# A change to a kernel

A Trainium2 kernel in Tile. Each change is traced through the code before it is run; then its result is given, and at the end why.

## The inputs

From the reference program:

~~~python
D_MODEL = 1024
BATCH = 1
SEQ = 256
DEPTH = 2
N_MIXERS = 2
N_CONV_LAYERS = (DEPTH + 1) // 2
N_ATTN_LAYERS = DEPTH // 2
N_HEADS = 16
HEAD_DIM = D_MODEL // N_HEADS
MOBA_BLOCK = 256
MOBA_TOP_K = 3
Q_CHUNK = 64
CONV_WIDTH = 31
D_FF = 4 * D_MODEL
N_MOD = 6
EPS = 1e-6
kernel_name = "hybrid_conv_moba_adaln_trunk"
_drawn_inputs = setup_inputs
def setup_inputs(seed: int = 0) -> dict:
    key = jax.random.key(seed)
    ks = iter(jax.random.split(key, 32))
    nrm = lambda shape, s: jax.random.normal(next(ks), shape, jnp.float32) * s
    D = D_MODEL
    return {
        "x": nrm((BATCH, SEQ, D), 1.0),
        "c": nrm((BATCH, D), 1.0),
        "ada_w": nrm((DEPTH, D, N_MOD * D), 0.5 * D ** -0.5),
        "ada_b": nrm((DEPTH, N_MOD * D), 0.02),
        "mix_norm_g": 1.0 + nrm((DEPTH, D), 0.1),
        "mlp_norm_g": 1.0 + nrm((DEPTH, D), 0.1),
        "conv_w_in": nrm((N_CONV_LAYERS, D, 2 * D), D ** -0.5),
        "conv_b_in": nrm((N_CONV_LAYERS, 2 * D), 0.02),
        "conv_dw": nrm((N_CONV_LAYERS, CONV_WIDTH, D), CONV_WIDTH ** -0.5),
        "conv_dw_b": nrm((N_CONV_LAYERS, D), 0.02),
        "conv_ln_g": 1.0 + nrm((N_CONV_LAYERS, D), 0.1),
        "conv_ln_b": nrm((N_CONV_LAYERS, D), 0.02),
        "conv_w_out": nrm((N_CONV_LAYERS, D, D), D ** -0.5),
        "conv_b_out": nrm((N_CONV_LAYERS, D), 0.02),
        "attn_w_qkv": nrm((N_ATTN_LAYERS, D, 3 * D), D ** -0.5),
        "attn_q_norm_g": 1.0 + nrm((N_ATTN_LAYERS, HEAD_DIM), 0.1),
        "attn_k_norm_g": 1.0 + nrm((N_ATTN_LAYERS, HEAD_DIM), 0.1),
        "attn_w_o": nrm((N_ATTN_LAYERS, D, D), D ** -0.5),
        "mlp_w1": nrm((DEPTH, D, D_FF), D ** -0.5),
        "mlp_w2": nrm((DEPTH, D_FF, D), D_FF ** -0.5),
    }
def setup_inputs(seed=0):
    import zlib
    import numpy as np
    out = dict(_drawn_inputs(seed))
    spreads = {}
    factors = {'conv_b_in': 8.0,
     'conv_dw_b': 7.632,
     'conv_ln_b': 8.0,
     'conv_b_out': 8.0,
     'attn_q_norm_g': 8.0,
     'attn_k_norm_g': 6.435}
    for name, (base, spread) in spreads.items():
        noise = np.random.default_rng([zlib.crc32(name.encode()), seed]).standard_normal(out[name].shape)
        drawn = base * np.exp(spread * noise) if base else spread * noise
        out[name] = __import__('jax').numpy.asarray(drawn.astype(out[name].dtype))
    for name, factor in factors.items():
        out[name] = (out[name] * factor).astype(out[name].dtype)
    return out
~~~

## The kernel

This version passes the check below. Parts that the changes do not touch are left out, as marked.

~~~python
from contextlib import ExitStack
import concourse.bass as bass
import concourse.tile as tile
from concourse import mybir
from concourse.masks import make_identity
from concourse._compat import with_exitstack
F32 = mybir.dt.float32
F32R = mybir.dt.float32r
I32 = mybir.dt.int32
AF = mybir.ActivationFunctionType
OP = mybir.AluOpType
AX = mybir.AxisListType
P = 128
S = 256
D = 1024
KT = D // P
FF = 4096
H = 16
DH = 64
TAPS = 31
EPS = 1e-6
NE = S + 2
PE_CONV = (4, 5, 6, 7, 2, 3)
DVE_CONV = (0, 1)
@with_exitstack
def trunk(ctx, tc, x, c, ada_w, ada_b, mix_g, mlp_g, w_in, b_in, dw, dw_b, ln_g, ln_b, w_out, b_out,
          w_qkv, qn_g, kn_g, w_o, w1, w2, out):
    nc = tc.nc
    sy, act, dve, pool, pe = nc.sync, nc.scalar, nc.vector, nc.gpsimd, nc.tensor
    ctx.enter_context(tc.manual_schedule(engines={mybir.EngineType.PE}))
    const = ctx.enter_context(tc.tile_pool(name="const", bufs=1))
    wp = ctx.enter_context(tc.tile_pool(name="wp", bufs=3))
    work = ctx.enter_context(tc.tile_pool(name="work", bufs=3))
# ... lines 34 to 40 stand in the diff
        return axp.tile([P, 512], F32, name=name, tag="a1", bufs=1)
    def mm_bank(name):
        return mmp.tile([P, 512], F32, name=name, tag="mm")
    clock = [0]
    later = []
    def at(d, f):
        later.append((clock[0] + d, f))
    def tick():
        clock[0] += 1
        due = [x for x in later if x[0] <= clock[0]]
        later[:] = [x for x in later if x[0] > clock[0]]
        for _, f in sorted(due, key=lambda x: x[0]):
            f()
    def drain():
        while later:
            tick()
    cctx = ExitStack()
    cp = cctx.enter_context(tc.tile_pool(name="conv", bufs=1))
    sctx = ExitStack()
    sp = sctx.enter_context(tc.tile_pool(name="start", bufs=1))
    ident = const.tile([P, P], F32, name="ident")
    make_identity(nc, ident)
# ... lines 63 to 65 left out
    def stage(name, parts, eng):
        rows = sp.tile([P, P], F32, name=name + "r")
# ... lines 68 to 77 left out
    def stage_t(name, rows):
        n = rows.shape[0]
        ps = aux("vt")
        pe.transpose(ps[:, :n], rows, ident[:n, :n])
        cols[name] = const.tile([P, n], F32, name=name)
        dve.tensor_copy(cols[name], ps[:, :n])
    def V(name, i=0, n=1):
        t, at_ = VEC[name]
        return cols[t][:, at_ + i:at_ + i + n]
    rows_a = stage("va", [("c", v128(c), 8)], sy)
    xt = sp.tile([P, 2, D], F32, name="xt", tag="xt")
    for t in range(2):
        sy.dma_start(xt[:, t], x[0, t * P:(t + 1) * P, :])
    warm = small.tile([P, 1], F32, name="warm")
    dve.memset(warm, 0.0)
    act.activation(warm, warm, AF.Sigmoid)
    rows_b = stage("vb", [("mix", v128(mix_g), 16), ("adab", v128(ada_b), 96)], act)
# ... lines 95 to 100 stand in the diff
    ones4 = const.tile([P, P], F32, name="ones4")
    pool.memset(ones4, 1.0 / 512)
    ones1 = const.tile([P, 1], F32, name="ones1")
    pool.memset(ones1, 1.0)
    onesD = const.tile([P, 1], F32, name="onesD")
    pool.memset(onesD, 1.0 / D)
    hsel = const.tile([P, 32], F32, name="hsel")
# ... lines 108 to 110 left out
    xT = const.tile([P, KT, S], F32, name="xT")
    xh = const.tile([P, KT, NE], F32R, name="xh")
    xl = const.tile([P, KT, NE], F32R, name="xl")
    pool.memset(xh[:, :, S:].bitcast(F32), 0.0)
    pool.memset(xl[:, :, S:].bitcast(F32), 0.0)
    rs_ext = const.tile([P, NE], F32, name="rs_ext")
    pool.memset(rs_ext, 1.0)
    mod = const.tile([P, 2, 6, KT], F32, name="mod")
    gm = const.tile([P, 2, 2, KT], F32, name="gm")
    sel4 = const.tile([P, 4], F32, name="sel4")
    sel = const.tile([P, 32], F32, name="sel")
    def rsqrt(v, n):
# ... lines 123 to 125 left out
        dve.tensor_scalar(i, v.bitcast(I32), 1, None, op0=OP.logical_shift_right)
        dve.tensor_scalar(y.bitcast(I32), i, -1.0, float(0x5F3759DF), op0=OP.mult, op1=OP.add)
        for _ in range(3):
            dve.tensor_mul(t, y, y)
            dve.scalar_tensor_tensor(t, t, -0.5, v, op0=OP.mult, op1=OP.mult)
            dve.scalar_tensor_tensor(y, t, 1.5, y, op0=OP.add, op1=OP.mult)
        return y
    def raw():
        return wp.tile([P, 2048], F32, name="raw", bufs=5)
    def load(src):
        r = raw()
        sy.dma_start(r, src)
        return r
    def split(r, pool_kt=3, parts=1):
        wh = wp.tile([P, 2048], F32R, name="wh")
        wl = wp.tile([P, 2048], F32R, name="wl")
        n = 2048 // parts
        for a in range(0, 2048, n):
            act.copy(wh[:, a:a + n], r[:, a:a + n])
            m = a + n - 256 * pool_kt
            dve.tensor_sub(wl[:, a:m], r[:, a:m], wh[:, a:m].bitcast(F32))
            if pool_kt:
                pool.tensor_tensor(wl[:, m:a + n], r[:, m:a + n], wh[:, m:a + n].bitcast(F32), op=OP.subtract)
        return wh, wl
    def kmajor(src):
        return src.rearrange("(k p) n -> p k n", p=P)
    def mm3(ps, wh, wl, ah, al, start, stop, **kw):
        pe.matmul(ps, wh, ah, start=start, stop=False, **kw)
        pe.matmul(ps, wh, al, start=False, stop=False, **kw)
        pe.matmul(ps, wl, ah, start=False, stop=stop, **kw)
    def ada_store(l, v, i0, n, ps):
# ... lines 157 to 163 left out
        if v in (1, 4):
            g = V("mix" if v == 1 else "mlp", 8 * l + i0, n)
            dve.scalar_tensor_tensor(gm[:, l, v // 4, i0:i0 + n], m, 1.0, g, op0=OP.add, op1=OP.mult)
    def ada_q(l, v, q, r):
        r = r.rearrange("p (k n) -> p k n", k=KT)
        ps = aux("ada")
        for k in range(KT):
            g = k % 4
            pe.matmul(ps[32 * g:32 * g + 32, 0:256], cond[:, k, :], r[:, k, :], start=(k < 4), stop=(k >= 4),
                      tile_position=(0, 32 * g), skip_group_check=True)
        rs = work.tile([P, 256], F32, name="ada_s", bufs=2)
        act.copy(rs, ps[:, :256])
        def fin():
            pc = aux("adac")
            for i in range(2):
                pe.matmul(pc[:, i:i + 1], rs[:, i * P:(i + 1) * P], ones1, start=True, stop=True)
            ada_store(l, v, 2 * q, 2, pc[:, :2])
        return fin
    def gemv4(ps, vec32, r, first, last):
        for g in range(4):
            pe.matmul(ps[32 * g:32 * g + 32, 0:256], vec32, r[:, 256 * g:256 * g + 256], start=first, stop=last,
                      tile_position=(0, 32 * g), skip_group_check=True)
    def gemv4_copy(ps):
        rs = work.tile([P, 256], F32, name="ada_s", bufs=2)
        act.copy(rs, ps[:, :256])
        return rs
    def gemv4_cols(rs):
        pc = aux("adac")
        for i in range(2):
            pe.matmul(pc[:, 4 * i:4 * i + 4], rs[:, i * P:(i + 1) * P], sel4, start=True, stop=True)
        return pc[:, :8].rearrange("p (i g) -> p g i", i=2)
# ... lines 195 to 204 stand in the diff
        if kp == 3:
            rs = gemv4_copy(ada_ps[l, v])
            return lambda: ada_store(l, v, 0, KT, gemv4_cols(rs))
    def ada_dve(l, v, kp):
        r = ada_load(l, v, kp)
        if kp == 0:
            ada_ps[l, v] = work.tile([P, D], F32, name="ada_a", bufs=2)
        for c0 in (0, 512):
            a = ada_ps[l, v][:, c0:c0 + 512]
            for j in range(2):
                k = 2 * kp + j
                w = r[:, 1024 * j + c0:1024 * j + c0 + 512]
                if k == 0:
                    dve.tensor_scalar(a, w, cond[:, k, 0:1], None, op0=OP.mult)
                else:
                    dve.scalar_tensor_tensor(a, w, cond[:, k, 0:1], a, op0=OP.mult, op1=OP.add)
        def fin():
            pc = aux("adac")
            for i in range(KT):
                pe.matmul(pc[:, i:i + 1], ada_ps[l, v][:, i * P:(i + 1) * P], ones1, start=True, stop=True)
# ... lines 225 to 236 stand in the diff
        dve.tensor_scalar(v0, ssq, 1.0 / D, EPS, op0=OP.mult, op1=OP.add)
        r0 = rsqrt(v0, 2)
        for i in range(0, KT, 2):
            ps = aux("xtp")
            for j in range(2):
# ... lines 242 to 291 stand in the diff
        for q in range(8):
            for g in range(4):
                pe.matmul(ps[32 * g:32 * g + 32, :S], W[:, g, q, :], G[:, g, 4 * q:4 * q + S],
                          start=(q == 0), stop=(q == 7), tile_position=(0, 32 * g))
        act.activation(vT[:, i, :], ps[:, :S], AF.Identity, bias=V("dw_b", i))
    def conv_dve(i):
        u, v = UT[i], vT[:, i, :]
        dve.tensor_scalar(v, u[:, 0:S], dwT[:, i, 0:1], V("dw_b", i), op0=OP.mult, op1=OP.add)
        for t in range(1, TAPS):
            dve.scalar_tensor_tensor(v, u[:, t:t + S], dwT[:, i, t:t + 1], v, op0=OP.mult, op1=OP.add)
    def load_q(v, q):
        return load(kmajor(ada_w[0, :, v * D + q * 256:v * D + (q + 1) * 256]))
    def load_in(kp, hf):
        r = sp.tile([P, 2048], F32, name="keep", bufs=4) if hf == 0 else raw()
        for j in range(2):
            sy.dma_start(r[:, 1024 * j:1024 * j + 1024].rearrange("p (a n) -> p a n", a=2),
# ... lines 308 to 310 left out
    def put_h1(i):
        g = gm[:, 0, 0, i:i + 1]
        act.activation(xh[:, i, :S], xnT[:, i, :], AF.Copy, scale=g)
        dve.scalar_tensor_tensor(xl[:, i, :S], xnT[:, i, :], g, xh[:, i, :S].bitcast(F32), op0=OP.mult, op1=OP.subtract)
    def put_h2(i):
        h = sp.tile([P, S], F32, name="h", bufs=3)
        dve.tensor_scalar(h, xnT[:, i, :], gm[:, 0, 0, i:i + 1], mod[:, 0, 0, i:i + 1], op0=OP.mult, op1=OP.add)
        act.copy(xh[:, i, :S], h)
        dve.tensor_sub(xl[:, i, :S], h, xh[:, i, :S].bitcast(F32))
    def in_mm(kp, wh, wl, outs):
        ns = (0, 4, 1, 5, 2, 6, 3, 7)
        order = [(n, j) for n in ns for j in range(2)] if kp == 3 else [(n, j) for j in range(2) for n in ns]
        for m, (n, j) in enumerate(order):
            i = 2 * kp + j
            o = 1024 * j + n * P
            mm3(outs[n], wh[:, o:o + P], wl[:, o:o + P], xh[:, i, :S], xl[:, i, :S],
                start=(i == 0 and n % 2 == 0), stop=(i == KT - 1), skip_group_check=True)
            if m % 4 == 3:
                tick()
    banks = [mm_bank("ci") for _ in range(4)]
    half = [b[:, j * S:(j + 1) * S] for b in banks for j in range(2)]
# ... lines 332 to 338 stand in the diff
    dve.tensor_add(sel, sel, ident[:, 64:96])
    dve.tensor_add(sel, sel, ident[:, 96:128])
    for i in range(KT):
        dve.tensor_mul(xnT[:, i, :], xT[:, i, :], r0ps[:, :S])
        if i < 2:
            put_h1(i)
    def scale_h(q):
        fin = ada_q(0, 1, q, rq[1, q])
        def go():
            fin()
# ... lines 349 to 363 stand in the diff
        if kp < 3:
            rq[1, kp + 1] = load_q(1, kp + 1)
            keep.append(load_in(kp + 1, 0))
        else:
            rq[0, 0] = load_q(0, 0)
        wh, wl = split(keep[kp], 0 if kp < 2 else 3, 2 if kp < 2 else 1)
        if kp < 3:
            scale_h(kp + 1)
        in_mm(kp, wh, wl, half)
        if kp == 0:
            rows_c = stage("vc", [("b_in", v128(b_in), 16), ("dw_b", v128(dw_b), 8), ("ln_g", v128(ln_g), 8),
                                  ("ln_b", v128(ln_b), 8), ("b_out", v128(b_out), 8), ("mlp", v128(mlp_g), 16),
                                  ("qn", qn_g, 1), ("kn", kn_g, 1)], pool)
            lw = conv_loads()
    ev = sp.tile([P, 8, S], F32, name="ev", tag="xt")
    for b in range(4):
        (act.copy if b % 2 else dve.tensor_copy)(ev[:, 2 * b:2 * b + 2, :].rearrange("p a b -> p (a b)"), banks[b])
    banks = [mm_bank("ci") for _ in range(4)]
    half2 = [b[:, j * S:(j + 1) * S] for b in banks for j in range(2)]
# ... lines 383 to 389 stand in the diff
            rq[0, kp + 1] = load_q(0, kp + 1)
        wh, wl = split(r)
# ... lines 392 to 422 stand in the diff
    for n, i in enumerate(order[:4]):
# ... lines 424 to 443 stand in the diff
    dve.tensor_mul(vv[:, 4:6], vv[:, 0:2], vv[:, 0:2])
    dve.tensor_sub(vv[:, 6:8], vv[:, 2:4], vv[:, 4:6])
    rl = rsqrt(vv[:, 6:8], 2)
# ... lines 447 to 453 stand in the diff
    yh = lp.tile([P, KT, S], F32R, name="yh")
    yl = lp.tile([P, KT, S], F32R, name="yl")
    for i in range(KT):
        dve.tensor_sub(vT[:, i, :], vT[:, i, :], rps[:, :S])
        dve.tensor_mul(vT[:, i, :], vT[:, i, :], rps[:, S:])
        act.activation(vT[:, i, :], vT[:, i, :], AF.Silu, bias=V("ln_b", i), scale=V("ln_g", i))
        dve.tensor_copy(yh[:, i, :], vT[:, i, :])
        dve.tensor_sub(yl[:, i, :], vT[:, i, :], yh[:, i, :].bitcast(F32))
    gqk = const.tile([P, 1], F32, name="gqk")
    dve.scalar_tensor_tensor(gqk, V("qn"), DH ** -0.5, V("kn"), op0=OP.mult, op1=OP.mult)
    gb = const.tile([P, KT], F32, name="gb")
    dve.tensor_mul(gb, mod[:, 0, 2, :], V("b_out", 0, 8))
    for i in range(KT):
        dve.tensor_scalar(xT[:, i, :], xT[:, i, :], gb[:, i:i + 1], None, op0=OP.add)
    def norm_prep(l, m, i, acc):
        if i == 0:
            act.activation(acc, xT[:, i, :], AF.Square)
        else:
            q = work.tile([P, S], F32, name="nsq")
            act.activation(q, xT[:, i, :], AF.Square)
            pool.tensor_tensor(acc, acc, q, op=OP.add)
        g = gm[:, l, m, i:i + 1]
        act.activation(xh[:, i, :S], xT[:, i, :], AF.Copy, scale=g)
        dve.scalar_tensor_tensor(xl[:, i, :S], xT[:, i, :], g, xh[:, i, :S].bitcast(F32), op0=OP.mult, op1=OP.subtract)
    def norm_shift(l, v):
        sh = mod[:, l, v, :]
        act.copy(xh[:, :, S], sh)
        dve.tensor_sub(xl[:, :, S], sh, xh[:, :, S].bitcast(F32))
    def norm_scale(acc):
        box = []
        def sums():
            ps = aux("nss")
# ... lines 486 to 488 left out
            dve.tensor_scalar(v, ps[:, :2], EPS, None, op0=OP.add)
            box.append(rsqrt(v, 2))
        def spread():
            ps = aux("nrs")
            for t in range(2):
                pe.transpose(ps[:, t * P:(t + 1) * P], box[0][:, t:t + 1].to_broadcast([P, P]), ident)
            dve.tensor_copy(rs_ext[:, :S], ps[:, :S])
        at(2, sums)
        at(3, spread)
    scaled = []
    def kouter(src, ah, al, gate, l, m):
        banks = [mm_bank("ko") for _ in range(4)]
        o8 = [b[:, j * S:(j + 1) * S] for b in banks for j in range(2)]
        for kp in range(4):
            wh, wl = split(load(kmajor(src[2 * kp * P:(2 * kp + 2) * P, :])))
# ... lines 504 to 506 left out
            for m_, (n, j) in enumerate(nj):
                i = 2 * kp + j
                o = 1024 * j + n * P
                mm3(o8[n], wh[:, o:o + P], wl[:, o:o + P], ah[:, i, :], al[:, i, :],
                    start=(i == 0 and n % 2 == 0), stop=(i == KT - 1), skip_group_check=True)
                if m_ % 8 == 7 and kp < 3:
                    tick()
        acc = work.tile([P, S], F32, name="acc", bufs=2)
        norm_shift(l, 3)
        for n in range(KT):
            dve.scalar_tensor_tensor(xT[:, n, :], o8[n], gate[:, n:n + 1], xT[:, n, :], op0=OP.mult, op1=OP.add)
            norm_prep(l, m, n, acc)
        norm_scale(acc)
    kouter(w_out[0], yh, yl, mod[:, 0, 2, :], 0, 1)
# ... lines 521 to 526 stand in the diff
                f()
# ... lines 528 to 534 stand in the diff
                s = mp.tile([P, S], F32, name="s2", bufs=4)
                act.activation(s, t[:, :S], AF.Relu, bias=t[:, S:S + 1])
# ... lines 537 to 544 stand in the diff
                    for k in range(KT):
# ... lines 546 to 557 stand in the diff
                ps = mm_bank("m2")
                for kc in range(4):
                    wh, wl = split(load(kmajor(w2[l, kc * D:(kc + 1) * D, b * 256:(b + 1) * 256])), 5 if l == 0 else 4)
                    for j in range(2):
                        for k in range(KT):
                            o = 256 * k + P * j
                            kk = kc * KT + k
                            mm3(ps[:, j * S:(j + 1) * S], wh[:, o:o + P], wl[:, o:o + P], sh[:, kk, :], sl[:, kk, :],
                                start=(kk == 0 and j == 0), stop=(kk == FF // P - 1), skip_group_check=True)
                        tick()
                    fill()
                for j in range(2):
                    n = 2 * b + j
                    dve.scalar_tensor_tensor(xT[:, n, :], ps[:, j * S:(j + 1) * S], mod[:, l, 5, n:n + 1], xT[:, n, :],
                                             op0=OP.mult, op1=OP.add)
                    if l == 0:
                        norm_prep(1, 0, n, acc)
                def put_out(b=b):
                    po = aux("ot")
                    for j in range(2):
                        for t in range(2):
                            pe.transpose(po[:, t * 256 + j * P:t * 256 + (j + 1) * P],
                                         xT[:, 2 * b + j, t * P:(t + 1) * P], ident)
                    o = mp.tile([P, 512], F32, name="ot", bufs=1)
                    act.copy(o, po)
                    sy.dma_start(out[0, :, b * 256:(b + 1) * 256].rearrange("(t p) n -> p t n", p=P),
                                 o.rearrange("p (t n) -> p t n", t=2))
                if l == 1:
                    at(1, put_out)
# ... lines 587 to 592 left out
    seq = [lambda l=l, v=v, q=q: ada_dve(l, v, q) for l, v in seq for q in range(4)]
    slots = [[] for _ in range(32)]
    for n, f in enumerate(seq):
        slots[n * 29 // len(seq)].append(f)
    mlp(0, slots)
    with tc.tile_pool(name="attn", bufs=1) as ap:
# ... lines 599 to 601 left out
                  allow_small_or_imprecise_dtypes=True)
        for a, w, base in ((0, 128, 0), (128, 256, 128)):
            pool.affine_select(dist[:, a:a + w], dist[:, a:a + w], pattern=[[-1, w]], base=base, channel_multiplier=1,
                               compare_op=OP.is_ge, fill=-1e30)
        slopes = ap.tile([P, H], F32, name="slopes")
        for h in range(H):
            pool.memset(slopes[:, h:h + 1], 2.0 ** (-8.0 * (h + 1) / H))
# ... lines 609 to 614 stand in the diff
                self.po = None
            def stats(self):
                tx = self.tx
                self.q = [ap.tile([P, S], F32, name="q", bufs=4) for _ in range(2)]
                self.k = [ap.tile([P, S], F32, name="k", bufs=4) for _ in range(2)]
                st = aux("st")
                for z, dst in ((0, self.q), (1, self.k)):
                    for j in range(2):
                        t = tx[z, j]
                        sq = ap.tile([P, S], F32, name="asq", bufs=4)
                        act.activation(sq, t[:, :S], AF.Square, bias=t[:, S:S + 1])
                        g = 2 * z + j
                        pe.matmul(st[32 * g:32 * g + 32, :S], hsel, sq, start=True, stop=True,
                                  tile_position=(0, 32 * g), skip_group_check=True)
                        dve.tensor_scalar(dst[j], t[:, :S], t[:, S:S + 1], None, op0=OP.add)
                self.sr = ap.tile([P, S], F32, name="sr", bufs=2)
                act.copy(self.sr, st[:, :S])
            def norms(self):
                st = aux("stt")
                for tt in range(2):
                    pe.transpose(st[:, tt * P:(tt + 1) * P], self.sr[:, tt * P:(tt + 1) * P], ident)
                vs = small.tile([P, 16], F32, name="vs")
                dve.tensor_scalar(vs.rearrange("p (g t h) -> p t g h", g=4, t=2),
                                  st[:, :S].rearrange("p (t g h) -> p t g h", t=2, g=4)[:, :, :, 0:2], EPS, None,
                                  op0=OP.add)
                self.r = rsqrt(vs, 16)
                self.rb = ap.tile([P, 8, DH], F32, name="rb", bufs=2)
                dve.tensor_copy(self.rb, self.r[:, 8:16, None].to_broadcast([P, 8, DH]))
            def values(self):
                pvt = aux("pvt")
# ... lines 645 to 651 stand in the diff
                act.copy(self.vt.rearrange("p a b -> p (a b)"), pvt)
            def keys(self):
                kb = aux("kb")
                for n in range(4):
                    pe.transpose(kb[:, n * P:(n + 1) * P], self.rb[:, 2 * n:2 * n + 2, :].rearrange("p a b -> p (a b)"),
                                 ident)
                for j in range(2):
                    dve.scalar_tensor_tensor(self.k[j], self.k[j], gqk, kb[:, j * S:(j + 1) * S],
                                             op0=OP.mult, op1=OP.mult)
            def scores(self, hh):
                j, h = divmod(hh, 2)
                hs = slice(h * DH, (h + 1) * DH)
                hd = 4 * self.b + hh
                bias = ap.tile([P, 384], F32, name="bias", bufs=3)
                pool.tensor_tensor(bias, dist, slopes[:, hd:hd + 1].to_broadcast([P, 384]), op=OP.mult)
                ss = aux("ss")
                q, k = self.q[j], self.k[j]
                pe.matmul(ss[:, 0:128], q[hs, 0:128], k[hs, 0:128], start=True, stop=False, skip_group_check=True)
                pe.matmul(ss[:, 128:384], q[hs, 128:256], k[hs, 0:256], start=False, stop=True, skip_group_check=True)
                p = self.p[hh] = ap.tile([P, 384], F32, name="p", bufs=4)
                mx = small.tile([P, 2], F32, name="mx")
                sm = small.tile([P, 2], F32, name="sm")
                for tt in range(2):
                    o = 4 * j + 2 * tt + h
                    dve.scalar_tensor_tensor(p[:, qt[tt]], ss[:, qt[tt]], self.r[:, o:o + 1], bias[:, qt[tt]],
                                             op0=OP.mult, op1=OP.add)
                    dve.tensor_reduce(mx[:, tt:tt + 1], p[:, qt[tt]], axis=AX.X, op=OP.max, negate=True)
                    act.activation(p[:, qt[tt]], p[:, qt[tt]], AF.Exp, bias=mx[:, tt:tt + 1],
                                   accum_out=sm[:, tt:tt + 1])
                dve.reciprocal(sm, sm)
                for tt in range(2):
                    dve.tensor_scalar(p[:, qt[tt]], p[:, qt[tt]], sm[:, tt:tt + 1], None, op0=OP.mult)
            def turn(self, hh):
                p = self.p[hh]
                pt = aux("pt")
                for n in range(3):
                    pe.transpose(pt[:, n * P:(n + 1) * P], p[:, n * P:(n + 1) * P], ident)
                self.pT[hh] = ap.tile([P, 384], F32, name="pT", bufs=3)
                act.copy(self.pT[hh], pt[:, :384])
            def product(self, hh):
                j, h = divmod(hh, 2)
                hs = slice(h * DH, (h + 1) * DH)
                if hh == 0:
                    self.po = held("po")
                oc = self.po[hs, j * S:(j + 1) * S]
                pT = self.pT[hh]
                pe.matmul(oc, self.vt[:, 2 * j, hs], pT[:, 0:256], start=(j == 0), stop=False, skip_group_check=True)
                pe.matmul(oc[:, 128:256], self.vt[:, 2 * j + 1, hs], pT[:, 256:384], start=False, stop=True,
                          skip_group_check=True)
                if h == 1:
                    i = 2 * self.b + j
# ... lines 703 to 737 stand in the diff
        "conv_ln_g", "conv_ln_b", "conv_w_out", "conv_b_out", "attn_w_qkv", "attn_q_norm_g", "attn_k_norm_g",
        "attn_w_o", "mlp_w1", "mlp_w2"]
_OUTS = [((1, 256, 1024), "float32")]
def kernel(**inputs):
    import numpy as np
    import concourse.bacc as bacc
    from concourse.bass_utils import run_bass_kernel_spmd
    nc = bacc.Bacc("TRN2", target_bir_lowering=False, num_devices=1)
    arrays, args = {}, []
    for name in _INS:
        a = np.ascontiguousarray(inputs[name])
        arrays[f"in_{name}_dram"] = a
        args.append(nc.dram_tensor(f"in_{name}_dram", a.shape, mybir.dt.from_np(a.dtype), kind="ExternalInput").ap())
    for i, (shape, dtype) in enumerate(_OUTS):
        args.append(nc.dram_tensor(f"out_{i}_dram", shape, mybir.dt.from_np(np.dtype(dtype)), kind="ExternalOutput").ap())
# ... lines 753 to 756 left out
~~~

## The check

Each version is built for the chip and then run in the instruction-level simulator with its race detector on. The run must end, and the outputs must be finite and agree with the reference within bounds. A version can fail by a data race, a semaphore race, a deadlock, NaN or inf, wrong values, a read of memory that it has not written, or a refusal by the build. The simulator fills memory that was never written with NaN and refuses most reads of bytes that still belong to an earlier tile. Tile gives a tile its slot at its first write; tiles of one tag take their slots in the order in which the code first writes them, while other ready work may be reordered; a deadlock over slots is found when the kernel is built. The race detector takes semaphore waits and drains, with what follows from them, as order. Queue order serves between TensorE's matmuls and transposes, except in the row-tile case below; on another engine it does not order a compute instruction's write after an earlier compute instruction's read, whatever the distance. It also counts as data races, when nothing orders them, two engines on one PSUM bank and 32-partition quadrant, reads included; two matmuls from different row tiles of one tiling mode into one bank and quadrant; and two Pool instructions in which different Q7 cores both read or both write the same 16 partitions, the cores being counted from each operand's start partition. A wait on an engine's compute instruction covers its earlier compute instructions. Most reads of SBUF or PSUM bytes last written under another tensor's name are refused, padding included.

## Change 1, to the kernel above

~~~diff
--- before.py
+++ after.py
@@ -34,7 +34,7 @@
     small = ctx.enter_context(tc.tile_pool(name="small", bufs=4))
     mmp = ctx.enter_context(tc.tile_pool(name="mmp", bufs=4, space=bass.MemoryType.PSUM))
     axp = ctx.enter_context(tc.tile_pool(name="axp", bufs=3, space=bass.MemoryType.PSUM))
-    dram = ctx.enter_context(tc.tile_pool(name="dram", bufs=2, space=bass.MemoryType.DRAM))
+    dram = ctx.enter_context(tc.tile_pool(name="dram", bufs=6, space=bass.MemoryType.DRAM))
     def aux(name):
         return axp.tile([P, 512], F32, name=name, tag="ax")
     def held(name):
@@ -95,6 +95,7 @@
     cond = const.tile([P, KT, 32], F32, name="cond")
     dve.memset(cond, 0.0)
     stage_t("va", rows_a)
+    stage_t("vb", rows_b)
     csig = small.tile([P, KT], F32, name="csig")
     act.activation(csig, V("c", 0, KT), AF.Sigmoid)
     dve.tensor_mul(cond[:, :, 0], V("c", 0, KT), csig)
@@ -195,10 +196,10 @@
     ada_ps = {}
     def ada_load(l, v, kp):
         return load(kmajor(ada_w[l, 2 * kp * P:(2 * kp + 2) * P, v * D:(v + 1) * D]))
-    def ada_pe(l, v, kp):
+    def ada_pe(l, v, kp, bank=held):
         r = ada_load(l, v, kp)
         if kp == 0:
-            ada_ps[l, v] = held("ada")
+            ada_ps[l, v] = bank("ada")
         for j in range(2):
             gemv4(ada_ps[l, v], cond[:, 2 * kp + j, :], r[:, 1024 * j:1024 * j + 1024],
                   kp == 0 and j == 0, kp == 3 and j == 1)
@@ -225,12 +226,13 @@
             ada_store(l, v, 0, KT, pc[:, :KT])
         if kp == 3:
             at(4, fin)
-    xnT = cp.tile([P, KT, S], F32, name="xnT")
+    xg = cp.tile([P, 2 * 1136], F32, name="xg")
+    xnT = xg[:, :KT * S].rearrange("p (k s) -> p k s", k=KT)
     dq = cp.tile([P, KT, 32], F32, name="dq")
-    dwT = cp.tile([P, KT, TAPS], F32, name="dwT")
+    dwT = cp.tile([P, len(DVE_CONV), TAPS], F32, name="dwT")
     def start_x():
         ssq = small.tile([P, 2], F32, name="ssq0")
-        junk = xnT.rearrange("p k s -> p (k s)")
+        junk = xg
         for t in range(2):
             act.activation(junk[:, t * D:(t + 1) * D], xt[:, t], AF.Square, accum_out=ssq[:, t:t + 1])
         v0 = small.tile([P, 2], F32, name="v0")
@@ -242,50 +244,47 @@
                 for t in range(2):
                     pe.transpose(ps[:, j * S + t * P:j * S + (t + 1) * P], xt[:, t, (i + j) * P:(i + j + 1) * P], ident)
             act.copy(xT[:, i:i + 2, :].rearrange("p a b -> p (a b)"), ps)
-        ps = aux("r0b")
+        ps = held("r0b")
         for t in range(2):
             pe.transpose(ps[:, t * P:(t + 1) * P], r0[:, t:t + 1].to_broadcast([P, P]), ident)
         return ps
     def conv_loads():
-        Dr = sp.tile([32, KT, P], F32, name="Dr")
+        Dr = sp.tile([P, D], F32, name="Dr")
         pool.memset(Dr, 0.0)
-        for g in range(4):
-            for j in range(4):
-                n = 8 if j < 3 else 7
-                src = dw[0, j:j + 4 * (n - 1) + 1:4, :].rearrange("q (i c) -> q i c", c=P)
-                act.dma_start(Dr[8 * g:8 * g + n, :, 32 * j:32 * j + 32], src[:, :, 32 * g:32 * g + 32])
+        for j in range(4):
+            sy.dma_start(Dr[32 * j:32 * j + (8 if j < 3 else 7), :], dw[0, j::4, :])
         dwr = sp.tile([TAPS, len(DVE_CONV), P], F32, name="dwr")
         pool.dma_start(dwr, dw[0].rearrange("t (i p) -> t i p", p=P)[:, :len(DVE_CONV), :])
         return Dr, dwr
     def conv_consts(Dr, dwr):
-        ps = aux("dqp")
-        for i in range(KT):
-            pe.matmul(ps[:, 32 * i:32 * i + 32], Dr[:, i, :], ident[:32, :32], start=True, stop=True)
-        dve.tensor_copy(dq.rearrange("p a b -> p (a b)"), ps[:, :256])
+        T = work.tile([P, D], F32, name="Tq", tag="ada_a", bufs=2)
+        dve.transpose(T, Dr)
+        dve.tensor_copy(dq.rearrange("p a (g q) -> p (a g) q", g=4), T.rearrange("p (n q) -> p n q", q=32)[:, :, :8])
         ps = aux("dwp")
         for i in DVE_CONV:
             pe.transpose(ps[:, TAPS * i:TAPS * (i + 1)], dwr[:, i, :], ident[:TAPS, :TAPS])
         n = len(DVE_CONV)
-        dve.tensor_copy(dwT[:, :n].rearrange("p a b -> p (a b)"), ps[:, :n * TAPS])
+        dve.tensor_copy(dwT.rearrange("p a b -> p (a b)"), ps[:, :n * TAPS])
     UT = {}
     def glu(i, psa, psg, ba, bg):
         sg = cp.tile([P, S], F32, name="sg", bufs=3)
         act.activation(sg, psg, AF.Sigmoid, bias=bg)
-        UT[i] = cp.tile([P, 288], F32, name=f"u{i}")
+        UT[i] = cp.tile([P, 288], F32, **({"name": "u", "bufs": 3} if i in PE_CONV else {"name": f"u{i}"}))
         pool.memset(UT[i][:, 0:TAPS - 1], 0.0)
         dve.scalar_tensor_tensor(UT[i][:, TAPS - 1:TAPS - 1 + S], psa, ba, sg, op0=OP.add, op1=OP.mult)
         if i in PE_CONV:
             du = dram.tile([P, 288], F32, name="du")
             sy.dma_start(du[:, :286], UT[i][:, :286])
             UT[i] = du
-    def conv_pe(i, vp):
+    def conv_pe(i):
         du = UT[i]
-        G = vp.tile([P, 4, 284], F32, name="G", bufs=2)
+        g0 = 1136 * (PE_CONV.index(i) % 2)
+        G = xg[:, g0:g0 + 1136].rearrange("p (g x) -> p g x", g=4)
         pool.memset(G[96:128, :, 283:284], 0.0)
         for j in range(4):
             w = 284 if j < 3 else 283
             sy.dma_start(G[32 * j:32 * j + 32, :, :w], du.rearrange("(g c) x -> c g x", g=4)[:, :, j:j + w])
-        W = vp.tile([P, 4, 8, 32], F32, name="W", bufs=2)
+        W = work.tile([P, D], F32, name="W", tag="ada_a", bufs=2).rearrange("p (g q m) -> p g q m", g=4, q=8)
         pool.tensor_tensor(W, dq[:, i].rearrange("p (g q) -> p g q", g=4)[:, :, :, None].to_broadcast([P, 4, 8, 32]),
                            sel[:, None, None, :].to_broadcast([P, 4, 8, 32]), op=OP.mult)
         ps = mm_bank("cv")
@@ -332,7 +331,6 @@
     rq = {(1, 0): load_q(1, 0)}
     keep = [load_in(0, 0)]
     r0ps = start_x()
-    stage_t("vb", rows_b)
     ada_q(0, 1, 0, rq[1, 0])()
     dve.tensor_copy(sel4, ident[:, 0:P:32])
     dve.tensor_add(sel, ident[:, 0:32], ident[:, 32:64])
@@ -349,15 +347,23 @@
             for i in (2 * q, 2 * q + 1):
                 put_h1(i)
         at(1, go)
-    shp = cp.tile([P, KT, 32], F32, name="shp")
-    pool.memset(shp, 0.0)
+    shw = cp.tile([P, D], F32, name="shw")
     def shift_h(q):
         fin = ada_q(0, 0, q, rq[0, q])
         def go():
             fin()
             for i in (2 * q, 2 * q + 1):
                 put_h2(i)
-            dve.tensor_copy(shp[:, 2 * q:2 * q + 2, 0], mod[:, 0, 0, 2 * q:2 * q + 2])
+            for c0 in (0, 512):
+                a = shw[:, c0:c0 + 512]
+                for j in range(2):
+                    k = 2 * q + j
+                    w = keep[q][:, 1024 * j + c0:1024 * j + c0 + 512]
+                    m = mod[:, 0, 0, k:k + 1]
+                    if k == 0:
+                        dve.tensor_scalar(a, w, m, None, op0=OP.mult)
+                    else:
+                        dve.scalar_tensor_tensor(a, w, m, a, op0=OP.mult, op1=OP.add)
         at(1, go)
     lw = None
     for kp in range(4):
@@ -383,7 +389,6 @@
     shift_h(0)
     stage_t("vc", rows_c)
     drain()
-    psb = held("shw")
     for kp in range(4):
         r = load_in(kp, 1)
         if kp < 3:
@@ -392,31 +397,32 @@
         if kp < 3:
             shift_h(kp + 1)
         in_mm(kp, wh, wl, half2)
-        for j in range(2):
-            gemv4(psb, shp[:, 2 * kp + j, :], keep[kp][:, 1024 * j:1024 * j + 1024],
-                  kp == 0 and j == 0, kp == 3 and j == 1)
         if kp == 0:
             conv_consts(*lw)
-    rs = gemv4_copy(psb)
     for i in range(4, 8):
         glu(i, half2[i - 4], half2[i], V("b_in", i), V("b_in", 8 + i))
-    fin_g1 = [ada_pe(0, 2, kp) for kp in range(2)]
-    bias0 = const.tile([P, 2, 2, 2], F32, name="bias0")
-    pc = gemv4_cols(rs).rearrange("p (a g) i -> p a g i", a=2)
+    bias0 = const.tile([P, 2, 4], F32, name="bias0")
+    pc = aux("shc")
+    for i in range(8):
+        pe.matmul(pc[:, i:i + 1], shw[:, i * P:(i + 1) * P], ones1, start=True, stop=True)
     for a in range(2):
-        dve.tensor_add(bias0[:, a], pc[:, a], V("b_in", 8 * a, 4).rearrange("p (g i) -> p g i", g=2))
-    bias0 = bias0.rearrange("p a g i -> p a (g i)")
+        dve.tensor_add(bias0[:, a], pc[:, 4 * a:4 * a + 4], V("b_in", 8 * a, 4))
     for i in range(4):
         glu(i, ev[:, i, :], ev[:, 4 + i, :], bias0[:, 0, i:i + 1], bias0[:, 1, i:i + 1])
     sctx.close()
     vp = cctx.enter_context(tc.tile_pool(name="convw", bufs=1))
     vT = vp.tile([P, KT, S], F32, name="vT")
-    fin_g1 = [ada_pe(0, 2, kp) for kp in range(2, 4)][-1]
     order = list(PE_CONV) + list(DVE_CONV)
+    fin = {}
+    fin[2] = [ada_pe(0, 2, kp) for kp in range(4)][-1]
     for n, i in enumerate(PE_CONV):
-        conv_pe(i, vp)
+        conv_pe(i)
         if n == 0:
-            fin_g1()
+            fin[2]()
+        if n == 2:
+            fin[4] = [ada_pe(0, 4, kp) for kp in range(4)][-1]
+        if n == 3:
+            fin[4]()
     for i in DVE_CONV:
         conv_dve(i)
     mps = aux("mean")
@@ -424,20 +430,29 @@
         pe.matmul(mps[:, :S], ones4, vT[:, i, :], start=(n == 0), stop=(n == 3))
     m0 = vp.tile([P, S], F32, name="m0")
     act.copy(m0, mps[:, :S])
-    fin_sc = [ada_pe(0, 4, kp) for kp in range(4)][-1]
+    fin[3] = [ada_pe(0, 3, kp) for kp in range(4)][-1]
+    accs = vp.tile([P, 2, S], F32, name="accs")
     vps = mm_bank("var")
-    lstat = []
+    def stat(srcs, start, stop):
+        for z, src in enumerate(srcs):
+            for t in range(2):
+                pe.matmul(vps[:, 2 * z + t:2 * z + t + 1], src[:, t * P:(t + 1) * P], onesD,
+                          start=start and z == 0 and t == 0, stop=stop, skip_group_check=True)
     for n, i in enumerate(order):
         dve.tensor_sub(vT[:, i, :], vT[:, i, :], m0)
         sq = vp.tile([P, S], F32, name="sq", bufs=3)
         act.activation(sq, vT[:, i, :], AF.Square)
-        for z, src in enumerate((vT[:, i, :], sq)):
-            for t in range(2):
-                pe.matmul(vps[:, 2 * z + t:2 * z + t + 1], src[:, t * P:(t + 1) * P], onesD,
-                          start=(n == 0 and t == 0 and z == 0), stop=(n == KT - 1), skip_group_check=True)
-        if n == 5:
-            fin_sc()
-            fin_sh = [ada_pe(0, 3, kp) for kp in range(4)][-1]
+        if n == 1:
+            for z, src in enumerate((vT[:, i, :], sq)):
+                pool.tensor_tensor(accs[:, z], prev[z], src, op=OP.add)
+        elif 1 < n < KT - 2:
+            for z, src in enumerate((vT[:, i, :], sq)):
+                pool.tensor_tensor(accs[:, z], accs[:, z], src, op=OP.add)
+        elif n >= KT - 2:
+            stat((vT[:, i, :], sq), n == KT - 2, False)
+        prev = (vT[:, i, :], sq)
+    stat((accs[:, 0], accs[:, 1]), False, True)
+    fin[3]()
     vv = small.tile([P, 8], F32, name="vv")
     dve.tensor_copy(vv[:, 0:2], vps[:, 0:2])
     dve.tensor_scalar(vv[:, 2:4], vps[:, 2:4], EPS, None, op0=OP.add)
@@ -447,7 +462,6 @@
     rps = aux("rps")
     for t in range(2):
         pe.transpose(rps[:, t * P:(t + 1) * P], vv[:, t:t + 1].to_broadcast([P, P]), ident)
-    fin_sh()
     for t in range(2):
         pe.transpose(rps[:, S + t * P:S + (t + 1) * P], rl[:, t:t + 1].to_broadcast([P, P]), ident)
     lp = cctx.enter_context(tc.tile_pool(name="lnout", bufs=1))
@@ -521,6 +535,19 @@
     cctx.close()
     def evict(ps, t):
         dve.tensor_mul(t, ps[:, :NE], rs_ext)
+    def four(splits, name, finish):
+        w = [splits(b) for b in range(2)]
+        ps = [mm_bank(name) for _ in range(4)]
+        for k in range(KT):
+            for f in range(4):
+                o = 256 * k + P * (f % 2)
+                wh, wl = w[f // 2]
+                mm3(ps[f][:, :NE], wh[:, o:o + P], wl[:, o:o + P], xh[:, k, :], xl[:, k, :],
+                    start=(k == 0), stop=(k == KT - 1))
+            if k % 2 == 1:
+                tick()
+        for f in range(4):
+            finish(ps[f], f)
     def mlp(l, slots):
         def fill():
             for f in slots.pop(0) if slots else ():
@@ -528,7 +555,6 @@
         with tc.tile_pool(name=f"mlp{l}", bufs=1) as mp:
             sh = mp.tile([P, FF // P, S], F32R, name="sh")
             sl = mp.tile([P, FF // P, S], F32R, name="sl")
-            held_back = []
             def finish(ps, f):
                 t = mp.tile([P, NE], F32, name="tx", bufs=3)
                 evict(ps, t)
@@ -537,8 +563,13 @@
                 act.activation(s, s, AF.Square)
                 dve.tensor_copy(sh[:, f, :], s)
                 dve.tensor_sub(sl[:, f, :], s, sh[:, f, :].bitcast(F32))
-            for b in range(FF // 256):
-                wh, wl = split(load(kmajor(w1[l, :, b * 256:(b + 1) * 256])), 5 if l == 0 else 4)
+            def w1_split(b):
+                return split(load(kmajor(w1[l, :, b * 256:(b + 1) * 256])), 5 if l == 0 else 4)
+            four(w1_split, "m1", finish)
+            fill()
+            fill()
+            for b in range(2, FF // 256):
+                wh, wl = w1_split(b)
                 for j in range(2):
                     f = 2 * b + j
                     ps = mm_bank("m1")
@@ -546,12 +577,8 @@
                         o = 256 * k + P * j
                         mm3(ps[:, :NE], wh[:, o:o + P], wl[:, o:o + P], xh[:, k, :], xl[:, k, :],
                             start=(k == 0), stop=(k == KT - 1))
-                    held_back.append((ps, f))
                     tick()
-                    if f >= 2:
-                        for a in held_back:
-                            finish(*a)
-                        held_back.clear()
+                    finish(ps, f)
                 fill()
             acc = work.tile([P, S], F32, name="acc", bufs=2)
             for b in range(D // 256):
@@ -609,6 +636,7 @@
         oh = ap.tile([P, KT, S], F32R, name="oh")
         ol = ap.tile([P, KT, S], F32R, name="ol")
         qt = (slice(0, 128), slice(128, 384))
+        fin_sh = []
         class Heads:
             def __init__(self, b):
                 self.b, self.tx, self.p, self.pT = b, {}, {}, {}
@@ -645,7 +673,7 @@
                 for j in range(2):
                     t = self.tx[2, j]
                     v = ap.tile([P, S], F32, name="v", bufs=4)
-                    dve.tensor_scalar(v, t[:, :S], t[:, S:S + 1], None, op0=OP.add)
+                    act.activation(v, t[:, :S], AF.Identity, bias=t[:, S:S + 1])
                     for tt in range(2):
                         pe.transpose(pvt[:, (2 * j + tt) * P:(2 * j + tt + 1) * P], v[:, tt * P:(tt + 1) * P], ident)
                 self.vt = ap.tile([P, 4, P], F32, name="vt", bufs=2)
@@ -703,35 +731,38 @@
                     ps = self.po[:, j * S:(j + 1) * S]
                     act.copy(oh[:, i, :], ps)
                     dve.tensor_sub(ol[:, i, :], ps, oh[:, i, :].bitcast(F32))
-        first = []
         for b in range(4):
             hb = Heads(b)
-            for z in range(3):
-                wh, wl = split(load(kmajor(w_qkv[0, :, z * D + b * 256:z * D + (b + 1) * 256])), 5)
+            def take(ps, n):
+                t = hb.tx[n // 2, n % 2] = ap.tile([P, NE], F32, name="tqkv", bufs=8)
+                evict(ps, t)
+            def qkv_split(z):
+                return split(load(kmajor(w_qkv[0, :, z * D + b * 256:z * D + (b + 1) * 256])), 5)
+            if b == 0:
+                four(qkv_split, "qkv", take)
+            for z in range(2 if b == 0 else 0, 3):
+                wh, wl = qkv_split(z)
                 for j in range(2):
                     ps = mm_bank("qkv")
                     for k in range(KT):
                         o = 256 * k + P * j
                         mm3(ps[:, :NE], wh[:, o:o + P], wl[:, o:o + P], xh[:, k, :], xl[:, k, :],
                             start=(k == 0), stop=(k == KT - 1))
-                    t = hb.tx[z, j] = ap.tile([P, NE], F32, name="tqkv", bufs=8)
-                    first.append((ps, t))
                     if (z, j) == (2, 0):
                         at(1, hb.stats)
                         at(2, hb.norms)
-                        at(3, hb.values)
-                        at(4, hb.keys)
+                        at(4, hb.values)
+                        at(5, hb.keys)
+                        if b == 3:
+                            at(6, lambda: fin_sh.append([ada_pe(1, 3, kp, aux) for kp in range(4)][-1]))
+                            at(8, lambda: fin_sh[0]())
                         for hh in range(4):
                             d = hh if b < 3 else hh // 2
-                            at(5 + d, lambda hb=hb, hh=hh: hb.scores(hh))
-                            at(7 + d, lambda hb=hb, hh=hh: hb.turn(hh))
-                            at(8 + d, lambda hb=hb, hh=hh: hb.product(hh))
+                            at(6 + d, lambda hb=hb, hh=hh: hb.scores(hh))
+                            at(8 + d, lambda hb=hb, hh=hh: hb.turn(hh))
+                            at(9 + d, lambda hb=hb, hh=hh: hb.product(hh))
                     tick()
-                    if b > 0 or z > 0:
-                        for a in first:
-                            evict(*a)
-                        first.clear()
-            ada_dve(1, 3, b)
+                    take(ps, 2 * z + j)
         kouter(w_o[0], oh, ol, mod[:, 1, 2, :], 1, 1)
     mlp(1, [[lambda q=q: ada_dve(1, 5, q)] for q in range(4)])
 _INS = ["x", "c", "ada_w", "ada_b", "mix_norm_g", "mlp_norm_g", "conv_w_in", "conv_b_in", "conv_dw", "conv_dw_b",
~~~

### Trace

1. The diff in order.
 - `dram` bufs goes from 2 to 6.
 - `stage_t("vb")` moves ahead of `csig`.
 - `ada_pe` gains `bank=held`.
 - `xg` [128, 2272] holds `xnT`, `junk` and both G halves; `dwT` shrinks to 2 rows.
 - `r0b` moves to tag "a1".
 - `Dr` becomes [128, 1024] with four DMAs; `dq` comes from a DVE 32x32 transpose; Tq and W share "ada_a".
 - `u` is a ring of 3.
 - `shw` sums replace `shp` and its gemv.
 - ada(0,2), (0,4), (0,3) move around the conv.
 - `accs` pre-sums six statistics on Pool.
 - `four` replaces held-back evictions in MLP and QKV.
 - Head steps shift by one tick; ada(1,3) goes through PE and an "ax" bank.

2. `stage_t("vb", rows_b)` follows the printed `rows_b = stage("vb", ...)`; `ident` is built earlier. Its "ax" bank is copied out at once. Closed.

3. Does `dq` keep its meaning? DMA j writes `Dr[32 * j:...]` from `dw[0, j::4, :]`. Of 31 taps, j=0,1,2 give 8 rows and j=3 gives 7, matching `8 if j < 3 else 7`. The old slice `j:j+4*(n-1)+1:4` also needed a rounded-up count. The memset of `Dr` covers rows 8 to 31 of each quadrant. The Trainium skill states that the DVE transposes each 32x32 block independently, so T[32j+c, 32n+q] = Dr[32j+q, 32n+c] = dw[j+4q, 32n+c]. With n = 4i+g the copy puts that at dq[32j+c, i, 8g+q]. The old matmul placed Dr[8g+q, i, 32j+c] there, which held dw[j+4q, 128i+32g+c]: the same value. In dq, strides 32 and 8 for a and g merge to 8, so the left view is legal.

4. Are all bytes of G written before PE reads them? g0 is 0 or 1136, and 1136+1136 = 2272 ends exactly at the tile. DMAs j=0..2 write 284 columns per g; j=3 writes 283 and the memset of `G[96:128, :, 283:284]` writes the last. Largest du column read is 2+284 = 286 exclusive, or 3+283 = 286, and du received `:286`. U columns 0..29 come from memset and 30..285 from the GLU. Columns 2048..2271 are first written here. All sit in one tile, so xnT's reads by `put_h1`/`put_h2` and conv i-2's matmul reads are waits that Tile derives for the new DMAs. No hole found.

5. Rings: "u" is written for 4,5,6,7,2,3; the fourth waits for the du DMA of 4, which depends only on finished writes. Six du tiles are all live. "ada_a" has 2 slots: Tq is read by the dq copy, W0 by conv 0, W2 waits for conv 0, and so on, with no `ada_dve` accumulator live in that stretch. `dwT[:, i]` uses i in (0,1) and has two rows. Could the G loads and ada loads block each other on sync? PE order is ada(0,2), conv 4, fin2, conv 5, conv 6, ada(0,4), conv 7, fin4. The PE work that a load waits for is all ahead of its consumer. No cycle appears.

6. "a1": r0b is written in `start_x`, read by the eight `tensor_mul`s, and freed before `held("ada")` of (0,2). Each ada bank is copied by `gemv4_copy` inside its own call. `ada_s` has 2 slots, with at most one or two live.

7. `shw`: each go(q) handles k = 2q, 2q+1; k=0 writes with `tensor_scalar`, the rest accumulate. go(0) runs in `drain()`; go(3) runs on the first tick of the kp=2 `in_mm`. `keep[q]` is in `sp`, and sctx closes after that. The ones1 matmuls give column i for columns 128i..128i+127; i=0..3 are values and 4..7 gates, as `pc[:, 4 * a:4 * a + 4]` wants. The old order was 256g+128i, which is the same 4a+index.

8. Statistics: n=1 adds `prev` (n=0) into accs, n=2..5 accumulate, so six channel tiles. n=6 calls stat with start on the first column only; by the Trainium skill that clears the bank's bits, so columns 1..3 overwrite first and then add. n=7 and accs add. The total is 8 tiles. sq has 3 buffers and prev is used one trip later. `accs` is [128, 2, 256], Pool operands are all SBUF and start at partition 0, so cores agree on partitions.

9. `four`: 4 mm banks, 2 of 3 wh/wl slots. Does rs_ext arrive before eviction? `at(2, sums)`, `at(3, spread)`; the k loop ticks at k=1,3,5,7, four ticks, so spread precedes `finish`. The functions run on those ticks use aux, not mm banks. Two fills replace those of b=0,1. For QKV, f maps to tx[f//2, f%2] and z restarts at 2; `take` is called while its own hb is bound.

10. Heads: let c be the clock at (2,0). stats at c+1 reads z=0,1, taken already. values at c+4 reads tx[2,1], taken after c+2. scores c+6..9, products c+9..12. For b=2 the product at c+12 falls after 2 + 6 + 4 ticks, at the end of kouter kp=1, before kp=2 reads i=4,5. For b=3 products fall at c+9 and c+10, while kp<3 gives only 2+6 = 8 ticks. The old products at 8 and 9 also exceeded 8 at the end, so hh=2,3 had to be drained before kp=3; the omitted lines 504 to 506 decide where, and the printed lines show no fault. Within tick 9, products 0 and 1 precede turns 2 and 3, so three pT slots serve. tqkv: tile 6b+n+8 reuses n; n=2 of b+1 waits for stats of b, already emitted.

11. ada(1,3) runs at c+6 of b=3, when po of b=2 is still in "a1" during the same tick; `aux` is passed, so no clash. Four raw loads rotate through 5 slots, freed in PE order. fin at c+8 is the end of kp=2, before `norm_shift(l, 3)` reads mod[:, 1, 3].

12. Space: in `conv`, xg adds 896 bytes and shw 3072, while dwT loses 744 and three u tiles 3456; W and G leave `convw`, accs adds 2048. Growth is nil. `act.activation(v, ..., AF.Identity, bias=...)` is an ordinary ScalarE form.

13. The forecast is a pass. The riskiest new access is the G DMA into `xg` over xnT and over an earlier G; it is closed by both being one Tile tile with every byte of G written. The remaining doubt lies in the omitted drain of kouter and in the fp32 form of `dve.transpose`.

Verdict before the run: it passes the check (chance of passing: 82 in 100).

### Result

The version passed the check.

## Why change 1 passed

A near version deadlocked:

~~~text
DeadlockException: Deadlock detected!
Tile ada_5455 (needed by I-5456, InstMatmult from kernel.py::185) is waiting for a slot of tag 'a1' of pool 'axp' (bufs=1); all of that tag's slots are held by po_5427.
Tile bias_5701 (needed by I-5702, InstTensorTensor from kernel.py::698) is waiting for a slot of tag 'bias' (without tag= or offset=, a tile's tag is its name) of pool 'attn' (bufs=3); all of that tag's slots are held by bias_5615, bias_5632, bias_5684.
[cut]
~~~

From that version to this one (the hunks that bear on the fault; one other is left out):

~~~diff
--- before.py
+++ after.py
@@ -197,8 +197,8 @@
     def ada_load(l, v, kp):
         return load(kmajor(ada_w[l, 2 * kp * P:(2 * kp + 2) * P, v * D:(v + 1) * D]))
-    def ada_pe(l, v, kp):
+    def ada_pe(l, v, kp, bank=held):
         r = ada_load(l, v, kp)
         if kp == 0:
-            ada_ps[l, v] = held("ada")
+            ada_ps[l, v] = bank("ada")
         for j in range(2):
             gemv4(ada_ps[l, v], cond[:, 2 * kp + j, :], r[:, 1024 * j:1024 * j + 1024],
@@ -759,7 +755,6 @@
                         at(5, hb.keys)
                         if b == 3:
-                            for kp in range(4):
-                                at(3 + kp, lambda kp=kp: fin_sh.append(ada_pe(1, 3, kp)))
-                            at(7, lambda: fin_sh[3]())
+                            at(6, lambda: fin_sh.append([ada_pe(1, 3, kp, aux) for kp in range(4)][-1]))
+                            at(8, lambda: fin_sh[0]())
                         for hh in range(4):
                             d = hh if b < 3 else hh // 2
~~~

The easiest place to break is the `ada(1,3)` bank. `held` gives tag "a1" with `bufs=1`, and `po` of each head block sits there from its product 0 to its product 3. For b=2 the products fall at c+9 to c+12. Block b=3 registers 6 ticks later, so in its ticks they are c+3 to c+6.

The near version placed `ada_pe(1, 3, kp)` at `at(3 + kp, ...)` with `held`. At tick 3 the stable sort runs product 0 of b=2 first, which takes `po`. The ada matmul then asks for "a1", while products 1 to 3, which would free it, stand later in PE's manual order. The message names the cycle: `ada_5455` waits for 'a1', held by `po_5427` (likely that of b=2). The `bias` line is likely the queue behind it.

Here `at(6, ... ada_pe(1, 3, kp, aux) ...)` asks for tag "ax" with 3 bufs. All four kp and `gemv4_copy` run in one call, so the bank's release needs no later PE work. At tick 6 product 3 of b=2 is also emitted before it. Whether `held` at tick 6 would also build was not run. The rule, a slot request that waits on work placed after it in a fixed order, comes from the code and the message.

The trace in hindsight. The forecast was right. Step 11 decided it: `po` in "a1" against `aux`. The product ticks that make the clash stand in step 10, and step 13 ranked the G DMA above it.

Step 1, "Head steps shift by one tick": `stats` and `norms` stay at 1 and 2; the later steps shift.
Step 10, "products at 8 and 9 also exceeded 8": only the 9 of hh=2,3 exceeds the 8 ticks; now 9 and 10 both do.

The ticks of step 11 (6 at the end of kp=1, 8 at the end of kp=2) and the bytes of step 12 recount correctly. The drain in step 10 rested on left-out lines. The pass settles that drain and the fp32 `dve.transpose` for the checker; on a chip they are not run.

To carry over. When work on a hand-ordered engine is moved among deferred steps, list who holds each single-slot tag at that tick and check that the release stands earlier in that engine's order.
